# A change to a kernel

A Trainium2 kernel in raw Bass. Each change is traced through the code before it is run; then its result is given, and at the end why.

## The inputs

From the reference program:

~~~python
D_MODEL = 1024
BATCH = 1
SEQ = 2048
DEPTH = 1
DEC_BATCH = 8
DEC_SEQ = 1
PAST_LEN = 4096
PAGE_SIZE = 128
HEAD_DIM = 64
CONV_WIDTH = D_MODEL // 4
CONV_K = 3
FOX_WIDTH = D_MODEL // 2
FOX_HEADS = FOX_WIDTH // HEAD_DIM
MEM_WIDTH = D_MODEL // 4
MEM_HEADS = MEM_WIDTH // HEAD_DIM
MEM_LEN = 256
MIX_WIDTH = CONV_WIDTH + FOX_WIDTH + MEM_WIDTH
D_FF = -(-8 * D_MODEL // (3 * 256)) * 256
Q_BLOCK = 128
EPS = 1e-6
IN_SIZES = (CONV_WIDTH, CONV_WIDTH, CONV_WIDTH, FOX_WIDTH, FOX_WIDTH, FOX_WIDTH, FOX_HEADS, MEM_WIDTH)
IN_WIDTH = sum(IN_SIZES)
kernel_name = "hymba_conv_fox_memory_decode_step"
_drawn_inputs = setup_inputs
def setup_inputs(seed: int = 0) -> dict:
    key = jax.random.key(seed)
    ks = jax.random.split(key, 24)
    n_pages = PAST_LEN // PAGE_SIZE
    n_pool = (DEC_BATCH * n_pages * 5) // 4
    f32 = jnp.float32
    nrm = lambda k, shape, s=1.0: jax.random.normal(k, shape, f32) * s
    page_table = jax.random.permutation(ks[0], n_pool)[:DEC_BATCH * n_pages].reshape(DEC_BATCH, n_pages).astype(jnp.int32)
    return {
        "x_prompt": nrm(ks[1], (BATCH, SEQ, D_MODEL)),
        "x_sample": nrm(ks[2], (DEC_BATCH, DEC_SEQ, D_MODEL)),
        "mem_prompt": nrm(ks[3], (BATCH, MEM_LEN, D_MODEL)),
        "cache_k": nrm(ks[4], (DEPTH, n_pool, PAGE_SIZE, FOX_HEADS, HEAD_DIM)),
        "cache_v": nrm(ks[5], (DEPTH, n_pool, PAGE_SIZE, FOX_HEADS, HEAD_DIM)),
        "cache_logf": jax.nn.log_sigmoid(2.0 + nrm(ks[6], (DEPTH, n_pool, PAGE_SIZE, FOX_HEADS), 1.0)),
        "state_conv": nrm(ks[7], (DEPTH, DEC_BATCH, CONV_K - 1, CONV_WIDTH)),
        "cache_mem_k": nrm(ks[8], (DEPTH, DEC_BATCH, MEM_LEN, MEM_HEADS, HEAD_DIM)),
        "cache_mem_v": nrm(ks[9], (DEPTH, DEC_BATCH, MEM_LEN, MEM_HEADS, HEAD_DIM)),
        "page_table": page_table,
        "norm1_g": 1.0 + nrm(ks[10], (DEPTH, D_MODEL), 0.1),
        "w_in": nrm(ks[11], (DEPTH, D_MODEL, IN_WIDTH), D_MODEL ** -0.5),
        "b_f": 2.0 + nrm(ks[12], (DEPTH, FOX_HEADS), 0.5),
        "conv_w": nrm(ks[13], (DEPTH, CONV_K, CONV_WIDTH), CONV_K ** -0.5),
        "mem_norm_g": 1.0 + nrm(ks[14], (DEPTH, D_MODEL), 0.1),
        "w_mem_kv": nrm(ks[15], (DEPTH, D_MODEL, 2 * MEM_WIDTH), D_MODEL ** -0.5),
        "out_norm_g": 1.0 + nrm(ks[16], (DEPTH, MIX_WIDTH), 0.1),
        "w_out": nrm(ks[17], (DEPTH, MIX_WIDTH, D_MODEL), MIX_WIDTH ** -0.5),
        "norm2_g": 1.0 + nrm(ks[18], (DEPTH, D_MODEL), 0.1),
        "w_gate": nrm(ks[19], (DEPTH, D_MODEL, D_FF), D_MODEL ** -0.5),
        "w_up": nrm(ks[20], (DEPTH, D_MODEL, D_FF), D_MODEL ** -0.5),
        "w_down": nrm(ks[21], (DEPTH, D_FF, D_MODEL), D_FF ** -0.5),
        "final_norm_g": 1.0 + nrm(ks[22], (D_MODEL,), 0.1),
    }
def setup_inputs(seed=0):
    import zlib
    import numpy as np
    out = dict(_drawn_inputs(seed))
    spreads = {}
    factors = {}
    for name, (base, spread) in spreads.items():
        noise = np.random.default_rng([zlib.crc32(name.encode()), seed]).standard_normal(out[name].shape)
        drawn = base * np.exp(spread * noise) if base else spread * noise
        out[name] = __import__('jax').numpy.asarray(drawn.astype(out[name].dtype))
    for name, factor in factors.items():
        out[name] = (out[name] * factor).astype(out[name].dtype)
    return out
~~~

## The kernel

This version passes the check below. Parts that the changes do not touch are left out, as marked.

~~~python
import itertools
from collections import namedtuple
from contextlib import ExitStack, contextmanager
import concourse.bass as bass
from concourse import mybir
F32 = mybir.dt.float32
F32R = mybir.dt.float32r
I32 = mybir.dt.int32
U32 = mybir.dt.uint32
ALU = mybir.AluOpType
ACT = mybir.ActivationFunctionType
AX = mybir.AxisListType
# ... lines 13 to 15 left out
P = 128
D = 1024
SEQ = 2048
HD = 64
CW = 256
FW = 512
MW = 256
FH = FW // HD
MH = MW // HD
MEM = 256
DB = 8
PAGES = 32
D_FF = 2816
DT = D // P
NT = SEQ // P
QCH = 4
FT = D_FF // P
PAIRS = FT // 2
# ... lines 34 to 42 left out
BLK = 512
# ... lines 44 to 67 left out
def alloc(ctx, nc):
# ... lines 69 to 71 left out
    def sb(name, shape, dt=F32):
        return ctx.enter_context(nc.sbuf_tensor(own_name(name), shape, dt))
    def ps(name, shape, dt=F32):
        return ctx.enter_context(nc.psum_tensor(own_name(name), shape, dt))
# ... lines 76 to 115 left out
def project_all(nc, c, io, scratch, dec, shared, common, key_pages, last_page, first_head, y_first):
    W = 428
    NB = 6
    RAWS, SPLIT, XS, OUTS, KEYS = 3, 5, 5, 4, 4
# ... lines 120 to 211 left out
        sb, psum = alloc(ctx, nc)
        h_hi = (c.halves[:].rearrange("p (d t) -> p d t", d=DT // 2), sb("h_hi", [P, DT // 2, 8 * P], F32R))
        h_lo = sb("h_lo", [P, DT, 8 * P], F32R)
        at = RAWS * 2 * W
        raw = common[:, 0:at].rearrange("p (r n) -> p r n", r=RAWS)
        hi, lo = sb("w_hi", [P, SPLIT, 2 * W], F32R), sb("w_lo", [P, SPLIT, 2 * W], F32R)
# ... lines 218 to 229 left out
        head_of, before = sb("head_of", [P, FH]), sb("tile_before", [P, NT, FH])
# ... lines 231 to 245 left out
        ps = psum("ps_proj", [P, 4, BLK])
# ... lines 247 to 251 left out
        kept = shared.o_t.rearrange("p b (e c) -> p (b e) c", e=2)
# ... lines 253 to 852 left out
def attend(nc, c, a, io, scratch, dec, key_of, cache, last_page, y_first, first_root):
    LAG = 3
    BANKS = 3
# ... lines 856 to 863 left out
        for after, item in work:
# ... lines 865 to 920 left out
        part, at = row_cols(head, i)
# ... lines 922 to 946 left out
    with ExitStack() as ctx:
        sb, psum = alloc(ctx, nc)
# ... lines 949 to 954 left out
        with stage(nc, names) as (block, s):
# ... lines 956 to 1154 left out
            def _(pe):
# ... lines 1156 to 1204 left out
                for n in range(SLOTS_ALL):
# ... lines 1206 to 1223 left out
                    if u:
# ... lines 1225 to 1227 left out
                        for r in range(QCH):
                            mm = pe.matmul(out[:, r * HD:(r + 1) * HD], a.o_t[:, k % 2, r * P:(r + 1) * P], c.fold[:], start=True, stop=True)
# ... lines 1230 to 1238 left out
            def _(act):
                def first_square(m):
                    at, width = first_groups[m]
# ... lines 1242 to 1324 left out
            def _(dve):
# ... lines 1326 to 1349 left out
                for n in range(SLOTS_ALL):
# ... lines 1351 to 1383 left out
                    if u:
                        k, parity = chunk_index[u.head, u.ch], u.head % 2
                        part = slice(QCH * u.ch, QCH * u.ch + QCH)
# ... lines 1387 to 1393 left out
def combine(nc, c, io, scratch, dec, first, y_first, first_root, stock, lead):
    N = NT + 1
    SAMP = NT
# ... lines 1397 to 1416 left out
    with ExitStack() as ctx:
        sb, psum = alloc(ctx, nc)
        xn, gain_t = sb("x_normed", [P, D]), c.gain_t
        ss_x, rstd_x = sb("x_sum_squares", [P, N]), sb("x_rstd", [P, N])
        w_hi, w_lo = sb("wo_hi", [P, DT, D], F32R), sb("wo_lo", [P, DT, D], F32R)
# ... lines 1422 to 1433 left out
        at = 0
        rows, at = stock[:, at:at + PW], at + PW
        own, at = stock[:, at:at + 4 * MW].rearrange("p (r i n) -> p r i n", r=2, i=2), at + 4 * MW
        state, at = stock[:, at:at + 3 * CW].rearrange("p (k n) -> p k n", k=3), at + 3 * CW
        weighted, at = stock[:, at:at + 3 * CW].rearrange("p (k n) -> p k n", k=3), at + 3 * CW
        own_head, at = stock[:, at:at + MW], at + MW
        pick = stock[:, at:at + DB * DB].rearrange("p (a b) -> p a b", a=DB)
        at = S1 * PART
        fox_rows, at = stock[:, at:at + FW], at + FW
        new_value, at = stock[:, at:at + FW], at + FW
        last, at = stock[:, at:at + 2 * CW], at + 2 * CW
        last_u, at = stock[:, at:at + CW], at + CW
        u = stock[:, at:at + 3 * CW].rearrange("p (k n) -> p k n", k=3)
        at = PARTS_END
        gate, at = stock[:, at:at + 2 * CW].rearrange("p (k n) -> p k n", k=2), at + 2 * CW
# ... lines 1449 to 1462 left out
        with stage(nc, names) as (block, s):
            w_in = (s.w_in0, s.w_in1, s.w_in2, s.w_in3)
            conv_in, y_in, x_in = (s.conv_in0, s.conv_in1), (s.y_in0, s.y_in1, s.y_in2), (s.x_in0, s.x_in1, s.x_in2)
            stored, h_stored = (s.st0, s.st1, s.st2), (s.h_st0, s.h_st1)
# ... lines 1467 to 1575 left out
            def _(pool):
# ... lines 1577 to 1586 left out
                def ahead_combos(g, half):
                    b11, b12, b21, b22 = weight_blocks(first[:, g])
# ... lines 1589 to 1593 left out
                        pool.tensor_tensor(t["t1"], b12, b11, ALU.subtract).then_inc(s.t_step, 1)
                        pool.tensor_tensor(t["t3"], b22, b12, ALU.subtract)
                    else:
                        pool.wait_ge(s.t_step, 2 * g + 1)
                        pool.tensor_tensor(t["t2"], b22, t["t1"], ALU.subtract).then_inc(s.t_step, 1)
                        pool.wait_ge(s.t_step, 2 * g + 2)
                        pool.tensor_tensor(t["t4"], b21, t["t2"], ALU.subtract)
# ... lines 1601 to 1660 left out
            def _(act):
# ... lines 1662 to 1669 left out
                def square(k):
# ... lines 1671 to 1678 left out
                    for m, (at, width) in enumerate(groups):
                        done = act.activation(junk[:, at:at + width], y[k % 3][:, at:at + width], ACT.Square, accum_out=ss[:, k, m:m + 1])
                    done.then_inc(s.squared, 1)
                def normalise(k):
# ... lines 1683 to 1685 left out
                    for m, (at, width) in enumerate(groups):
                        done = act.activation(yn[k % 2][:, at:at + width], y[k % 3][:, at:at + width], ACT.Copy, scale=rstd[:, k, m:m + 1])
# ... lines 1688 to 1734 left out
            def _(dve):
# ... lines 1736 to 1785 left out
                def sample_conv():
# ... lines 1787 to 1791 left out
                    for back in range(3):
                        done = dve.tensor_tensor(weighted[0:DB, back, :], state[0:DB, 2 - back, :], conv_w[0:DB, back, :], ALU.mult)
# ... lines 1794 to 1855 left out
            def _(pe):
                def turn(k):
# ... lines 1858 to 1878 left out
                def mem_values(r):
# ... lines 1880 to 1883 left out
                    for i in range(2):
                        b = 2 * r + i
                        for t in range(2):
                            mm = pe.matmul(ps_m[0:MH, i, :], dec.mem_scores[:, (2 * b + t) * MH:(2 * b + t + 1) * MH], mem_v[:, b, t, :],
                                           start=(t == 0), stop=(t == 1))
                    mm.then_inc(s.m_made, 1)
                def own_sums(r):
# ... lines 1891 to 1893 left out
                    for i in range(2):
                        b = 2 * r + i
                        mm = pe.matmul(ps_s[0:DB, 0, :], pick[0:MH, b, :], own[0:MH, r % 2, i, :], start=(b == 0), stop=(b == DB - 1))
                    mm.then_inc(s.added, 1)
                def sample_products():
                    pe.wait_ge(s.y_lo, 2 * N)
                    for e in range(2):
                        cols = slice(e * BLK, (e + 1) * BLK)
                        out = ps_y[0:LOW_ROWS + DB, SAMP % 2, cols]
                        for d in range(DT):
# ... lines 1904 to 1910 left out
                            mm = pe.matmul(out, both, w_lo[:, d, cols], start=False, stop=(d == DT - 1))
                        mm.then_inc(s.made, 1)
                turn(0)
                for k in range(N):
# ... lines 1915 to 1919 left out
                    for d in range(DT):
                        if k == 0:
                            pe.wait_ge(s.w_lo, d + 1)
# ... lines 1923 to 1926 left out
                        if d == (4 if k else 6) and k + 1 < N:
                            turn(k + 1)
                        for e in range(2):
                            cols = slice(e * BLK, (e + 1) * BLK)
                            out = ps_y[0:rows_of(k), k % 2, cols]
                            y_hi, y_lo = y_part(k, 0, d, d + 1)[:, 0], y_part(k, 1, d, d + 1)[:, 0]
                            pe.matmul(out, y_hi, w_hi[:, d, cols], start=(d == 0), stop=False)
                            pe.matmul(out, y_hi, w_lo[:, d, cols], start=False, stop=False)
                            mm = pe.matmul(out, y_lo, w_hi[:, d, cols], start=False, stop=(d == DT - 1))
                    mm.then_inc(s.made, 1)
                    if k == 3:
                        pe.wait_ge(s.picked, DB + 1)
                        pe.wait_ge(s.summed, 1)
# ... lines 1940 to 1942 left out
                            own_sums(k - FIRST - 1)
                        if k < FIRST + ROUNDS:
                            mem_values(k - FIRST)
WIDTHS = (344, 344, 340)
PROMPT = (344, 344, 336)
BASES = (0, 344, 688)
STARTS = (0, 688, 1376)
COLUMNS = (0, 688, 1376)
# ... lines 1951 to 1958 stand in the diff
PARTS_END = 6 * PART
A11, A12, S3, A22, S1, S2 = range(6)
LAST_STORES = 16
LEAD = 9 * max(WIDTHS)
def second_combos(lead):
    return lead[:, D:D + 2 * DT * P].rearrange("p (c d n) -> p c d n", c=4, d=DT // 2)
def token_parts(stock):
    return stock[:, 0:PARTS_END].rearrange("p (i d t) -> p i d t", i=6, d=DT // 2)
def first_operands(halves):
    h, n = DT // 2, WIDTHS[0]
    both = halves[:].rearrange("p (s x) -> p s x", s=2)
# ... lines 1970 to 1972 left out
def sample_halves(halves):
    at = DT // 2 * (WIDTHS[0] + P)
    return halves[:, at:at + 2 * DT * DB]
def sample_tail(stock):
    at = PARTS_END + 2 * DT * P
# ... lines 1978 to 1980 left out
def down_halves(halves, j, pair):
    first, at = 8, 8 + 2 * j * P
    return halves[:, first:at].rearrange("p (k j t) -> p k j t", k=2, j=j), halves[:, at:at + 3 * j * pair + P - pair]
def weight_combos(stock):
    return stock[:, PARTS_END:PARTS_END + 2 * DT * P].rearrange("p (c d n) -> p c d n", c=4, d=DT // 2)
def load_tokens(sp, scratch, stock, sc, first_in, others_in):
    n, part = WIDTHS[sc], token_parts(stock)
    src = scratch.h2t.rearrange("(d p) t -> p d t", p=P)
    for dst, d, half in ((A11, 0, 0), (S3, 0, 1), (A22, DT // 2, 1), (A12, DT // 2, 0)):
        at = COLUMNS[sc] + half * n
        sp.dma_start(part[:, dst, :, 0:n], src[:, d:d + DT // 2, at:at + n]).then_inc(first_in if dst == A11 else others_in, 16)
# ... lines 1992 to 1998 left out
PASSES = ("m2", "m5", "m4", "m3", "m1", "m6", "m7")
# ... lines 2000 to 2005 left out
def down_buffers(stock):
    at = PILE * BLK
# ... lines 2008 to 2012 left out
def last_results(stock):
    return stock[:, PARTS_END:PARTS_END + 7 * max(WIDTHS)].rearrange("p (a t) -> p a t", a=7)
def down_rows(w_down):
    return w_down.rearrange("(j a p) n -> p a j n", a=2, p=P)
def gate_up(nc, c, io, scratch, raw, stock, lead):
    SC, ITEMS, M = len(WIDTHS), 2 * PAIRS, len(ORDER)
    N = SC * ITEMS
    W = max(WIDTHS)
    H = DT // 2
    with ExitStack() as ctx:
        sb, psum = alloc(ctx, nc)
# ... lines 2024 to 2046 stand in the diff
                return g % 2 == 1
            def out_of(g):
                return last_out[:, 3:7] if g == N - 1 else act_out
            def sums_of(g):
                return last_out[:, 0:3] if g == N - 1 else sil[:, 0:3]
            def stored_before(q):
                return 16 * sum(len(run_pieces(k // PAIRS)) for k in range(q))
            def all_but_sample(g):
                return PROMPT[g // ITEMS]
# ... lines 2056 to 2062 stand in the diff
                return ap.rearrange("p m d n -> p (m d) n")
            def h_part(m, low, n):
                return h_rest[low][:, m - 1, :, 0:n] if m else h_first[:, low, :, 0:n]
            def operands(b, name):
                if b == 0 and name == "b11":
                    return base_first[:, 0], base_first[:, 1]
                at = SLOT[name] if name in SLOT else BASE[b][name]
                return w_hi[b][:, at], w_lo[b][:, at]
            def s_combo(eng, sc, name):
                n = WIDTHS[sc]
                x = [part[:, i, :, 0:n] for i in range(6)]
                step = 4 * sc - 4
                if name == "s1":
                    eng.wait_ge(s.h_in, 48 * sc)
                    eng.wait_ge(s.a11_in, 16 * sc)
                    eng.tensor_tensor(x[S1], x[S3], x[A22], ALU.add).then_inc(s.s_step, 1)
                elif name == "s2":
                    eng.wait_ge(s.s_step, step + 1)
                    eng.tensor_tensor(x[S2], x[S1], x[A11], ALU.subtract).then_inc(s.s_step, 1)
                elif name == "s3":
                    eng.wait_ge(s.s_step, step + 2)
# ... lines 2084 to 2091 stand in the diff
                    if g >= N:
                        return
                    if g >= 3:
                        sp.wait_ge(s.b_lo, g - 2)
                    sp.wait_ge(s.d_lo, g - 1)
                    sp.dma_start(raw[:, g % 2], gate_up_weights(io, g)).then_inc(w_in[g % 2], 16)
                def tokens(sc):
                    sp.wait_ge(s.h_lo, M * sc - 1)
                    if sc == SC - 1:
                        sp.wait_ge(c.last_h, LAST_STORES)
                        sp.wait_ge(s.tail_out, 32)
                    load_tokens(sp, scratch, stock, sc, s.a11_in, s.h_in)
                def down_ahead():
                    pile, acts, _ = down_buffers(stock)
                    sp.wait_ge(s.h_lo, M * SC - 1)
                    for j in range(PILE):
                        sp.dma_start(pile[:, j, :], down_rows(io.w_down)[:, 0, j, 0:BLK]).then_inc(s.ahead, 16)
                    sp.dma_start(acts[0], scratch.act_c[KEPT.index(PASSES[0]), 0]).then_inc(s.ahead, 16)
                sp.wait_ge(c.last_x, 16)
                sp.dma_start(tail_x[0:DB * DT, :], scratch.x1[SEQ:TOKENS, :].rearrange("t (d n) -> (t d) n", d=DT)).then_inc(s.tail_in, 16)
                sp.wait_ge(s.tail_rooted, 1)
                sp.dma_start(scratch.root, tail_squares[0:DB]).then_inc(s.root_out, 16)
                for g in range(N):
                    if g == 1:
                        sp.wait_ge(s.root_out, 16)
                        sp.dma_start(tail_root, scratch.root.rearrange("t o -> o t").to_broadcast([P, DB])).then_inc(s.root_in, 16)
                    if g == 0 or is_up(g):
                        weights(g + 2)
                    if is_up(g):
                        weights(g + 3)
                    if g == 5:
                        sp.wait_ge(s.tail_step, 2)
                        h2t = scratch.h2t.rearrange("(d p) t -> p d t", p=P)
                        for half in range(2):
                            at = COLUMNS[-1] + half * WIDTHS[-1] + PROMPT[-1]
                            sp.dma_start(h2t[:, :, at:at + SHARE], tail_h[:, :, half * SHARE:(half + 1) * SHARE]).then_inc(s.tail_out, 16)
                    if g % ITEMS == 5 and g // ITEMS + 1 < SC:
                        tokens(g // ITEMS + 1)
                    if g == 2 * ITEMS + 9:
                        sp.wait_ge(s.stored, stored_before(2 * PAIRS))
                        sp.wait_ge(s.sum_stored, stored_before(2 * PAIRS))
                        down_ahead()
                    if is_up(g) and g < N - 1:
                        j = g % ITEMS // 2
                        sp.wait_ge(s.act, g // 2 + 1)
                        for p, at, t, n in run_pieces(g // ITEMS):
                            dst = scratch.act_c[0:3, p, :, j, at:at + n].rearrange("m p t -> p m t")
                            sp.dma_start(dst, sums_of(g)[:, :, t:t + n]).then_inc(s.sum_stored, 16)
# ... lines 2140 to 2148 left out
                sp.wait_ge(s.ahead, 16 * (PILE + 1))
            @block.gpsimd
            def _(pool):
                def combos(g):
                    if g >= N:
                        return
                    b11, b12, b21, b22 = weight_blocks(raw[:, g % 2])
                    t = {name: combo[:, SLOT[name]] for name in ("t1", "t2", "t3", "t4")}
                    pool.wait_ge(w_in[g % 2], 16 * (g // 2))
                    pool.wait_ge(s.t_lo, g)
                    pool.tensor_tensor(t["t1"], b12, b11, ALU.subtract).then_inc(s.t_step, 1)
                    pool.tensor_tensor(t["t3"], b22, b12, ALU.subtract)
                    pool.wait_ge(s.t_step, 2 * g - 3)
                    pool.tensor_tensor(t["t2"], b22, t["t1"], ALU.subtract).then_inc(s.t_step, 1)
                    pool.wait_ge(s.t_step, 2 * g - 2)
                    pool.tensor_tensor(t["t4"], b21, t["t2"], ALU.subtract).then_inc(s.t_made, 1)
                def base_lo(g):
                    if g >= N:
                        return
                    pool.wait_ge(s.b_hi, g + 1)
                    if g == 1:
                        pool.wait_ge(c.last_h, LAST_STORES)
                    b, hi, lo = raw[:, g % 2], w_hi[g % 2], w_lo[g % 2]
                    if g % 2:
                        at = BASE[1]["b11"]
                        pool.tensor_tensor(shape(lo[:, at:at + 2]), b[:, :, 0:P], shape(hi[:, at:at + 2]).bitcast(F32), ALU.subtract).then_inc(s.b_lo, 1)
                        return
                    at = BASE[0]["b21"]
                    pool.tensor_tensor(base_first[:, 1], b[:, 0:H, 0:P], base_first[:, 0].bitcast(F32), ALU.subtract)
                    pool.tensor_tensor(lo[:, at], b[:, H:DT, 0:P], hi[:, at].bitcast(F32), ALU.subtract).then_inc(s.b_lo, 1)
                pool.tensor_scalar(tail_squares[0:DB], tail_squares[0:DB], 1.0 / D, EPS, ALU.mult, ALU.add).then_inc(s.tail_var, 1)
                pool.wait_ge(s.tail_var, 1)
                pool.tensor_tensor(tail_squares[0:DB], tail_squares[0:DB], c.minus_half[0:DB], ALU.pow).then_inc(s.tail_rooted, 1)
                for g in range(N):
                    base_lo(g + 1)
                    combos(g + 2)
                    sc, i = g // ITEMS + 1, g % ITEMS
                    if sc < SC:
                        if i in (8, 12, 16):
                            s_combo(pool, sc, ("s1", "s2", "s3")[(i - 8) // 4])
                        if i == ITEMS - 1:
                            s_combo(pool, sc, "s4")
            @block.scalar
            def _(act):
                def combos_hi(g):
                    if g >= N:
                        return
                    if g >= 2:
# ... lines 2197 to 2203 stand in the diff
                    act.activation(shape(w_hi[g % 2][:, 0:4]), shape(combos_second if g == 1 else combo), ACT.Copy).then_inc(s.t_hi, 1)
                def base_hi(g):
                    if g >= N:
                        return
                    if g >= 2:
                        act.wait_ge(w_in[g % 2], 16 * (g // 2))
                        act.wait_ge(s.done, M * (g - 1))
                    if g == 1:
                        act.wait_ge(c.last_x, 16)
                    hi, b, at, last = w_hi[g % 2], raw[:, g % 2], BASE[g % 2]["b21"], BASE[g % 2]["b22"]
                    if g % 2:
                        act.activation(shape(hi[:, at - 1:at + 1]), b[:, :, 0:P], ACT.Copy)
                    else:
                        if g:
                            act.activation(base_first[:, 0], b[:, 0:H, 0:P], ACT.Copy)
                        act.activation(hi[:, at], b[:, H:DT, 0:P], ACT.Copy)
# ... lines 2220 to 2273 stand in the diff
                        return
                    dve.wait_ge(s.t_hi, g + 1)
                    dve.tensor_tensor(shape(w_lo[g % 2][:, 0:4]), shape(combos_second if g == 1 else combo), shape(w_hi[g % 2][:, 0:4]).bitcast(F32), ALU.subtract).then_inc(s.t_lo, 1)
                def base_lo(g):
                    if g >= N:
                        return
                    last, at = BASE[g % 2]["b22"], BASE[g % 2]["b21"]
                    dve.wait_ge(s.b_hi, g + 1)
                    if g == 0:
                        dve.tensor_tensor(w_lo[0][:, at], raw[:, 0, H:DT, 0:P], w_hi[0][:, at].bitcast(F32), ALU.subtract).then_inc(s.b_first, 1)
                        dve.wait_ge(c.last_x, 16)
                    dve.tensor_tensor(w_lo[g % 2][:, last], raw[:, g % 2, H:DT, P:2 * P], w_hi[g % 2][:, last].bitcast(F32), ALU.subtract).then_inc(s.d_lo, 1)
                def tokens_lo(sc, m):
                    n = WIDTHS[sc]
# ... lines 2288 to 2377 stand in the diff
            @block.tensor
            def _(pe):
                for g in range(N):
                    sc, i, n, b, q = g // ITEMS, g % ITEMS, width(g), g % 2, g // 2
                    if g:
                        pe.wait_ge(s.b_lo, g)
                    if g >= 2:
                        pe.wait_ge(s.t_lo, g + 1)
# ... lines 2386 to 2417 stand in the diff
    N, J = MS * TILES, PAIRS
    ENTRIES = MS * J
    HALF = (slice(0, 6), slice(6, J))
    QUARTER = (slice(0, 3), slice(3, 6), slice(6, 8), slice(8, J))
    SAMP, FOLD = (5, 6), 7
    SAMP_AT = 3
    SAMP_SETS = {"m2": (0, 2), "m4": (0, 1), "m5": (1, 2), "m3": (1, 0)}
    PAIR = 2 * DB
# ... lines 2426 to 2428 left out
    LEFT, RIGHT = slice(0, BLK), slice(BLK, D)
# ... lines 2430 to 2432 left out
    with ExitStack() as ctx:
        sb, psum = alloc(ctx, nc)
        acc = sb("acc", [P, 2, TILES, D])
        w_hi, w_lo = sb("wd_hi", [P, SLOTS_W, BLK], F32R), sb("wd_lo", [P, SLOTS_W, BLK], F32R)
        a_hi, samp = down_halves(c.halves, J, PAIR)
        a_lo = sb("act_lo", [P, 2, J, P], F32R)
# ... lines 2439 to 2444 left out
        at = PARTS_END + 7 * max(WIDTHS)
        rows = stock[:, at:at + BLK]
        ps = psum("ps_down", [P, 8, BLK])
        parts = samp[:, 0:3 * J * PAIR].rearrange("p (s j h t) -> p s j h t", s=3, j=J, h=2)
        names = ("d_in0 d_in1 d_in2 d_in3 d_in4 d_in5 d_in6 d_in7 d_in8 d_in9 stage_in0 stage_in1 stage_in2 combined w_hi w_lo w_used "
                 "a_in0 a_in1 a_hi a_lo gain_in x_in0 x_in1 x_in2 x_in3 x_in4 x_in5 x_in6 x_in7 "
                 "made res squared var rstd normed stored s_in zeroed folded s_sum s_hi s_lo s_made s_row s_fold s_res xs_in s_squared "
                 "s_var s_rstd s_normed s_stored left_squared left_gained left_var left_normed left_stored")
        with stage(nc, names) as (block, s):
# ... lines 2454 to 2606 left out
            def _(act):
# ... lines 2608 to 2638 left out
                for n in range(N):
# ... lines 2640 to 2642 left out
                    if n == 1:
                        act.wait_ge(s.s_sum, 1)
                        act.wait_ge(s.zeroed, 1)
                        for k in range(3):
                            done = act.activation(parts[:, k, :, 0, :], samp_raw[:, :, k], ACT.Copy)
# ... lines 2648 to 2672 left out
            def _(dve):
# ... lines 2674 to 2677 left out
                def piece_lo(n, i):
                    part = pieces(n)[i]
                    dve.wait_ge(s.a_hi, (pieces_through(n - 1) if n else 0) + i + 1)
                    dve.tensor_tensor(a_lo[:, n % 2, part], act_raw[n % 2][:, part], a_hi[:, n % 2, part].bitcast(F32), ALU.subtract).then_inc(s.a_lo, 1)
                def accumulate(n):
# ... lines 2683 to 2688 left out
                    for a, e, op in ADDED[PASSES[m]]:
                        to = acc[:, a, p, e * BLK:(e + 1) * BLK]
                        done = dve.tensor_tensor(to, to, ps[:, n % BANKS, :], op)
# ... lines 2692 to 2704 left out
                for n in range(N):
# ... lines 2706 to 2711 left out
                    if n == 1:
                        dve.wait_ge(s.s_hi, 1)
                        for k in range(3):
                            done = dve.tensor_tensor(parts[:, k, :, 1, :], samp_raw[:, :, k], parts[:, k, :, 0, :].bitcast(F32), ALU.subtract)
# ... lines 2716 to 2737 left out
            def _(pe):
                def sample_products(m, j):
# ... lines 2740 to 2742 left out
                    first, end = PASSES[m] in ("m2", "m5") and j == 0, PASSES[m] in ("m4", "m3") and j == J - 1
# ... lines 2744 to 2747 left out
                    mm = pe.matmul(ps[:, SAMP[e], :], samp[:, at:at + P], w_lo[:, slot, :], start=False, stop=end)
                    if end:
                        mm.then_inc(s.s_made, 1)
                for n in range(N):
# ... lines 2752 to 2754 left out
                    for j in range(J):
                        first, end, slot = j == 0, j == J - 1, (m * J + j) % SLOTS_W
# ... lines 2757 to 2764 left out
                        mm = pe.matmul(out, a_lo[:, n % 2, j, :], w_hi[:, slot, :], start=False, stop=end)
# ... lines 2766 to 2777 left out
def decoder_step(nc, io):
# ... lines 2779 to 2786 left out
    with ExitStack() as whole:
        sb, _ = alloc(whole, nc)
        ident, minus_half = sb("ident", [P, P]), sb("minus_half", [P, 1])
        common, stock = sb("common", [P, 4 * D]), sb("stock", [P, 12 * FW + 5 * D])
        first = common[:].rearrange("p (a d n) -> p a d n", a=2, d=DT)
# ... lines 2792 to 2799 left out
        c = group(halves=halves, gain_t=gain_t, mix_gain=mix_gain, ident=ident, minus_half=minus_half, ident_r=early_sb("ident_r", [P, P], F32R), causal_r=early_sb("causal_r", [P, P], F32R),
# ... lines 2801 to 2806 left out
                  last_h=whole.enter_context(nc.semaphore("last_h")), last_x=whole.enter_context(nc.semaphore("last_x")),
                  chunk_stored=tuple(whole.enter_context(nc.semaphore(f"chunk_stored{k}")) for k in range(NT // QCH)),
                  row_stored=tuple(whole.enter_context(nc.semaphore(f"row_stored{k}")) for k in range(2)),
# ... lines 2810 to 2880 left out
~~~

## The check

Each version is built for the chip and then run in the instruction-level simulator with its race detector on. The run must end, and the outputs must be finite and agree with the reference within bounds. A version can fail by a data race, a semaphore race, a deadlock, NaN or inf, wrong values, a read of memory that it has not written, or a refusal by the build. The simulator fills memory that was never written with NaN and refuses most reads of bytes that still belong to an earlier tile.

## Change 1, to the kernel above

~~~diff
--- before.py
+++ after.py
@@ -1951,8 +1951,10 @@
 SHARE = DB // 2
 PAIRED = SEQ // 2
 HALVES = ("a11", "a12", "a21", "a22")
-ORDER = ("b11", "t2", "t3", "t1", "b21", "t4", "b22")
-SLOT = {"t2": 0, "t3": 1, "t1": 2, "t4": 3}
+ORDER = ("b11", "t1", "t2", "b21", "t3", "b22", "t4")
+BANK = {"b11": 0, "t2": 0, "t3": 0, "t4": 0, "t1": 1, "b21": 2, "b22": 3}
+ADDS = {"t2": "b11", "t3": "t2", "t4": "t3"}
+SLOT = {"t1": 0, "t2": 1, "t3": 2, "t4": 3}
 BASE = ({"b21": 4, "b22": 5}, {"b11": 4, "b21": 5, "b22": 6})
 TOKENS = SEQ + DB
 PART = DT // 2 * max(WIDTHS)
@@ -2024,23 +2026,24 @@
         h_first, base_first = first_operands(c.halves)
         h_rest = sb("h_hi", [P, M - 1, H, W], F32R), sb("h_lo", [P, M - 1, H, W], F32R)
         tail_x, tail_h, tail_root, tail_squares = sample_tail(stock)
-        first = stock[:, 12 * FW + 5 * D - 2 * W:12 * FW + 5 * D].rearrange("p (b t) -> p b t", b=2)
+        at = 12 * FW + 5 * D
+        u2_even, p1 = stock[:, at - 2 * W:at - W], stock[:, at - W:at]
         part, combo = token_parts(stock), weight_combos(stock)
         w0_hi, w0_lo = sb("w0_hi", [P, M - 1, H, P], F32R), sb("w0_lo", [P, M - 1, H, P], F32R)
         w_hi, w_lo = (w0_hi, sb("w1_hi", [P, M, H, P], F32R)), (w0_lo, sb("w1_lo", [P, M, H, P], F32R))
-        u2 = sb("u2", [P, 2, W])
+        u2 = (u2_even, sb("u2_odd", [P, W])[:])
         act_out, sil = [lead[:, 4 * k * W:4 * (k + 1) * W].rearrange("p (a t) -> p a t", a=4) for k in range(2)]
         u3 = lead[:, 8 * W:9 * W]
         combos_second = second_combos(lead)
         last_out = last_results(stock)
         ps = psum("ps_gate_up", [P, 8, BLK])
-        source_of = (A11, S2, S3, S1, A12, A22, S2)
-        names = ("w_in0 w_in1 t_step t_made t_hi t_lo b_hi b_lo d_lo a11_in h_in s_step h_hi h_lo b_first done p1 u2 u3 u4 c22 c11 c21 c12 silu "
-                 "quarter summed act stored sum_stored s_stored ahead t2_hi t2_lo tail_in tail_var tail_rooted root_out root_in tail_turned tail_step tail_out")
+        source_of = (A11, S1, S2, A12, S3, A11, A22)
+        names = ("w_in0 w_in1 t_step t_made t_hi t_lo b_hi b_lo d_lo a11_in h_in s_step h_hi h_lo b_first done p1 u2 u3 u4 c22 c11 c12 silu "
+                 "quarter summed act stored sum_stored s_stored ahead t1_hi t1_lo tail_in tail_var tail_rooted root_out root_in tail_turned tail_step tail_out")
         with stage(nc, names) as (block, s):
             w_in = (s.w_in0, s.w_in1)
             def source(sc, m):
-                return part[:, source_of[m] if sc or m < M - 1 else A11, :, 0:WIDTHS[sc]]
+                return part[:, source_of[m], :, 0:WIDTHS[sc]]
             def width(g):
                 return WIDTHS[g // ITEMS]
             def is_up(g):
@@ -2056,7 +2059,7 @@
             def done(g, name):
                 return M * g + ORDER.index(name) + 1
             def product_bank(g, name):
-                return ps[:, (M * g + ORDER.index(name)) % 8, :]
+                return ps[:, 4 * (g % 2) + BANK[name], :]
             def product(g, name):
                 return product_bank(g, name)[:, 0:width(g)]
             def shape(ap):
@@ -2084,8 +2087,8 @@
                     eng.tensor_tensor(x[S3], x[A11], x[S3], ALU.subtract).then_inc(s.s_step, 1)
                 else:
                     eng.wait_ge(s.s_step, step + 3)
-                    eng.wait_ge(s.h_lo, M * sc + 1)
-                    eng.tensor_tensor(x[S2], x[A12], x[S2], ALU.subtract).then_inc(s.s_step, 1)
+                    eng.wait_ge(s.h_lo, M * sc)
+                    eng.tensor_tensor(x[A11], x[A12], x[S2], ALU.subtract).then_inc(s.s_step, 1)
             @block.sync
             def _(sp):
                 def weights(g):
@@ -2197,7 +2200,7 @@
                         act.wait_ge(s.t_made, g - 1)
                         act.wait_ge(s.done, M * (g - 1))
                     if g == 0:
-                        act.activation(w_hi[0][:, 0], combo[:, 0], ACT.Copy).then_inc(s.t2_hi, 1)
+                        act.activation(w_hi[0][:, 0], combo[:, 0], ACT.Copy).then_inc(s.t1_hi, 1)
                         tokens_hi(0, 1)
                         act.activation(shape(w_hi[0][:, 1:4]), shape(combo[:, 1:4]), ACT.Copy).then_inc(s.t_hi, 1)
                         return
@@ -2220,54 +2223,70 @@
                     act.activation(hi[:, last], b[:, H:DT, P:2 * P], ACT.Copy).then_inc(s.b_hi, 1)
                 def tokens_hi(sc, m):
                     n = WIDTHS[sc]
-                    if sc and m == 6:
-                        act.wait_ge(s.s_step, 4 * sc)
-                    elif sc and m == 0:
+                    name = ORDER[m]
+                    if sc and name == "b11":
                         act.wait_ge(s.a11_in, 16 * sc)
-                    elif sc and m in (4, 5):
+                    elif sc and name in ("b21", "t4"):
                         act.wait_ge(s.h_in, 48 * sc)
                     elif sc:
-                        act.wait_ge(s.s_step, 4 * sc - 4 + {1: 2, 2: 3, 3: 1}[m])
+                        act.wait_ge(s.s_step, 4 * sc - 4 + {"t1": 1, "t2": 2, "t3": 3, "b22": 4}[name])
                     if sc >= 1:
                         act.wait_ge(s.done, M * (ITEMS * sc - 1) + m + 1)
                     act.activation(h_part(m, 0, n), source(sc, m), ACT.Copy).then_inc(s.h_hi, 1)
+                def gated(g, which, ready):
+                    act.wait_ge(ready, g + 1)
+                    act.activation(sil[:, which, 0:width(g)], sil[:, which, 0:width(g)], ACT.Silu).then_inc(s.silu, 1)
                 combos_hi(0)
-                for m in (2, 3):
-                    tokens_hi(0, m)
+                tokens_hi(0, 2)
                 base_hi(0)
-                for m in range(4, M):
+                for m in range(3, M):
                     tokens_hi(0, m)
                 for g in range(N):
                     n, b = width(g), g % 2
+                    turn = g // ITEMS + 1 if g % ITEMS == ITEMS - 1 and g // ITEMS + 1 < SC else 0
                     if g + 1 < N:
                         base_hi(g + 1)
                     act.wait_ge(s.done, done(g, "b11"))
-                    if g >= 2:
-                        act.wait_ge(s.c11, g - 1)
-                    act.activation(first[:, b, 0:n], product(g, "b11"), ACT.Copy).then_inc(s.p1, 1)
+                    if g >= 1:
+                        act.wait_ge(s.c11, g)
+                    act.activation(p1[:, 0:n], product(g, "b11"), ACT.Copy).then_inc(s.p1, 1)
+                    if turn:
+                        tokens_hi(turn, 0)
                     if g + 1 < N:
                         combos_hi(g + 1)
+                    act.wait_ge(s.done, done(g, "t2"))
+                    if g == 0:
+                        act.wait_ge(s.t_lo, 2)
+                    if g == 1:
+                        act.wait_ge(c.last_h, LAST_STORES)
+                    if g >= 2:
+                        act.wait_ge(s.c12, g - 1)
+                    act.activation(u2[b][:, 0:n], product(g, "t2"), ACT.Copy).then_inc(s.u2, 1)
+                    if turn:
+                        for m in (1, 2):
+                            tokens_hi(turn, m)
+                    act.wait_ge(s.done, done(g, "t3"))
+                    if g >= 1:
+                        act.wait_ge(s.c22, g)
+                    act.activation(u3[:, 0:n], product(g, "t3"), ACT.Copy).then_inc(s.u3, 1)
+                    if turn:
+                        for m in range(3, M):
+                            tokens_hi(turn, m)
                     if is_up(g):
-                        if g % ITEMS == ITEMS - 1 and g // ITEMS + 1 < SC:
-                            for m in range(M):
-                                tokens_hi(g // ITEMS + 1, m)
                         continue
-                    act.wait_ge(s.c22, g + 1)
-                    act.activation(sil[:, 3, 0:n], sil[:, 3, 0:n], ACT.Silu).then_inc(s.silu, 1)
-                    act.wait_ge(s.c11, g + 1)
-                    act.activation(sil[:, 0, 0:n], sil[:, 0, 0:n], ACT.Silu).then_inc(s.silu, 1)
-                    act.wait_ge(s.c21, g + 1)
-                    act.activation(sil[:, 1, 0:n], sil[:, 1, 0:n], ACT.Silu).then_inc(s.silu, 1)
-                    act.wait_ge(s.c12, g + 1)
-                    act.activation(sil[:, 2, 0:n], sil[:, 2, 0:n], ACT.Silu).then_inc(s.silu, 1)
+                    gated(g, 0, s.c11)
+                    gated(g, 3, s.c22)
+                    gated(g, 2, s.c12)
+                    act.wait_ge(s.done, done(g, "t4"))
+                    act.activation(sil[:, 1, 0:n], product(g, "t4"), ACT.Silu).then_inc(s.silu, 1)
             @block.vector
             def _(dve):
                 def combos_lo(g):
                     if g >= N:
                         return
                     if g == 0:
-                        dve.wait_ge(s.t2_hi, 1)
-                        dve.tensor_tensor(w_lo[0][:, 0], combo[:, 0], w_hi[0][:, 0].bitcast(F32), ALU.subtract).then_inc(s.t2_lo, 1)
+                        dve.wait_ge(s.t1_hi, 1)
+                        dve.tensor_tensor(w_lo[0][:, 0], combo[:, 0], w_hi[0][:, 0].bitcast(F32), ALU.subtract).then_inc(s.t1_lo, 1)
                         tokens_lo(0, 1)
                         dve.wait_ge(s.t_hi, 1)
                         dve.tensor_tensor(shape(w_lo[0][:, 1:4]), shape(combo[:, 1:4]), shape(w_hi[0][:, 1:4]).bitcast(F32), ALU.subtract).then_inc(s.t_lo, 1)
@@ -2288,90 +2307,94 @@
                     dve.wait_ge(s.h_hi, M * sc + m)
                     dve.tensor_tensor(h_part(m, 1, n), source(sc, m), h_part(m, 0, n).bitcast(F32), ALU.subtract).then_inc(s.h_lo, 1)
                 def quarter(g, name, base, which, read):
-                    n, b, q = width(g), g % 2, g // 2
+                    n, q = width(g), g // 2
                     dst = (out_of(g) if is_up(g) else sil)[:, which, 0:n]
                     dve.wait_ge(s.done, done(g, name))
                     dve.tensor_tensor(dst, base, product(g, name), ALU.add).then_inc(read, 1)
                     if is_up(g):
                         dve.wait_ge(read, g + 1)
-                        dve.wait_ge(s.silu, 4 * q + {3: 1, 0: 2, 1: 3, 2: 4}[which])
+                        dve.wait_ge(s.silu, 4 * q + {0: 1, 3: 2, 2: 3}[which])
                         dve.tensor_tensor(dst, dst, sil[:, which, 0:n], ALU.mult).then_inc(s.quarter, 1)
+                def last_quarter(g):
+                    n, q = width(g), g // 2
+                    dve.wait_ge(s.done, done(g, "t4"))
+                    dve.wait_ge(s.silu, 4 * q + 4)
+                    dve.tensor_tensor(out_of(g)[:, 1, 0:n], product(g, "t4"), sil[:, 1, 0:n], ALU.mult).then_inc(s.quarter, 1)
                 def act_sums(g, which):
                     n, kept, q = width(g), all_but_sample(g), g // 2
                     a11, a21, a12, a22 = [out_of(g)[:, k, 0:n] for k in range(4)]
                     one, two, five = [sums_of(g)[:, k, 0:n] for k in range(3)]
-                    dve.wait_ge(s.quarter, 4 * q + {0: 2, 1: 3, 2: 4}[which])
+                    dve.wait_ge(s.quarter, 4 * q + {0: 2, 2: 3, 1: 4}[which])
                     if which == 0:
                         dve.tensor_tensor(one, a11, a22, ALU.add)
                     elif which == 1:
                         dve.tensor_tensor(two, a21, a22, ALU.add).then_inc(s.summed, 1)
-                        dve.wait_ge(s.summed, 2 * q + 1)
-                        dve.tensor_tensor(a21[:, 0:kept], a21[:, 0:kept], a11[:, 0:kept], ALU.subtract)
+                        dve.wait_ge(s.summed, 2 * q + 2)
+                        dve.tensor_tensor(a21[:, 0:kept], a21[:, 0:kept], a11[:, 0:kept], ALU.subtract).then_inc(s.act, 1)
                     else:
                         dve.tensor_tensor(five, a11, a12, ALU.add).then_inc(s.summed, 1)
-                        dve.wait_ge(s.summed, 2 * q + 2)
-                        dve.tensor_tensor(a12[:, 0:kept], a12[:, 0:kept], a22[:, 0:kept], ALU.subtract).then_inc(s.act, 1)
+                        dve.wait_ge(s.summed, 2 * q + 1)
+                        dve.tensor_tensor(a12[:, 0:kept], a12[:, 0:kept], a22[:, 0:kept], ALU.subtract)
                 def sample_turned():
-                    by_row = product_bank(1, "t3")[:, BLK - DB * DT:].rearrange("p (t d) -> p d t", t=DB)
+                    by_row = product_bank(1, "b21")[:, BLK - DB * DT:].rearrange("p (t d) -> p d t", t=DB)
                     dve.wait_ge(s.tail_turned, 1)
+                    dve.wait_ge(s.done, done(1, "b21"))
                     dve.tensor_tensor(tail_h, by_row, c.gain_t[:].unsqueeze(2).to_broadcast([P, DT, DB]), ALU.mult).then_inc(s.tail_step, 1)
                 def sample_scaled():
                     dve.wait_ge(s.root_in, 16)
                     dve.wait_ge(s.tail_step, 1)
                     dve.tensor_tensor(tail_h, tail_h, tail_root.unsqueeze(1).to_broadcast([P, DT, DB]), ALU.mult).then_inc(s.tail_step, 1)
                 combos_lo(0)
-                for m in (2, 3):
-                    tokens_lo(0, m)
+                tokens_lo(0, 2)
                 base_lo(0)
-                for m in range(4, M):
+                for m in range(3, M):
                     tokens_lo(0, m)
                 for g in range(N):
                     n, b, q = width(g), g % 2, g // 2
                     turn = g // ITEMS + 1 if g % ITEMS == ITEMS - 1 and g // ITEMS + 1 < SC else 0
-                    dve.wait_ge(s.p1, g + 1)
-                    dve.wait_ge(s.done, done(g, "t2"))
+                    if turn:
+                        tokens_lo(turn, 0)
                     if g == 0:
                         dve.wait_ge(c.last_h, LAST_STORES)
-                    dve.tensor_tensor(u2[:, b, 0:n], product(g, "t2"), first[:, b, 0:n], ALU.add).then_inc(s.u2, 1)
                     if g + 1 < N:
                         combos_lo(g + 1)
                         base_lo(g + 1)
-                    dve.wait_ge(s.done, done(g, "t3"))
+                    dve.wait_ge(s.u2, g + 1)
+                    dve.wait_ge(s.done, done(g, "t1"))
+                    dve.tensor_tensor(u2[b][:, 0:n], u2[b][:, 0:n], product(g, "t1"), ALU.add).then_inc(s.u4, 1)
+                    if turn:
+                        tokens_lo(turn, 1)
                     if g == 1:
                         sample_turned()
-                    dve.wait_ge(s.u2, g + 1)
-                    if g == 0:
-                        dve.wait_ge(s.t_lo, 2)
-                    dve.tensor_tensor(u3[:, 0:n], u2[:, b, 0:n], product(g, "t3"), ALU.add).then_inc(s.u3, 1)
-                    if turn:
-                        tokens_lo(turn, 0)
-                    dve.wait_ge(s.u3, g + 1)
                     if is_up(g):
                         dve.wait_ge(s.stored, stored_before(q))
                         if g // ITEMS == SC - 1:
                             dve.wait_ge(s.s_stored, 16 * (q - (SC - 1) * PAIRS))
+                    else:
+                        dve.wait_ge(s.sum_stored, stored_before(q))
+                    if g == 0:
+                        dve.wait_ge(s.t_lo, 2)
+                    dve.wait_ge(s.p1, g + 1)
+                    quarter(g, "b21", p1[:, 0:n], 0, s.c11)
+                    if turn:
+                        tokens_lo(turn, 2)
+                    dve.wait_ge(s.u3, g + 1)
                     quarter(g, "t1", u3[:, 0:n], 3, s.c22)
-                    dve.tensor_tensor(u2[:, b, 0:n], u2[:, b, 0:n], product(g, "t1"), ALU.add).then_inc(s.u4, 1)
-                    if turn:
-                        tokens_lo(turn, 1)
-                    if not is_up(g):
-                        dve.wait_ge(s.sum_stored, stored_before(q))
-                    quarter(g, "b21", first[:, b, 0:n], 0, s.c11)
                     if is_up(g):
                         act_sums(g, 0)
                     if turn:
-                        tokens_lo(turn, 2)
-                    quarter(g, "t4", u3[:, 0:n], 1, s.c21)
-                    if is_up(g):
-                        act_sums(g, 1)
-                    if turn:
                         tokens_lo(turn, 3)
                     dve.wait_ge(s.u4, g + 1)
-                    quarter(g, "b22", u2[:, b, 0:n], 2, s.c12)
+                    quarter(g, "b22", u2[b][:, 0:n], 2, s.c12)
                     if is_up(g):
                         act_sums(g, 2)
                     if turn:
-                        for m in range(4, M):
+                        tokens_lo(turn, 4)
+                    if is_up(g):
+                        last_quarter(g)
+                        act_sums(g, 1)
+                    if turn:
+                        for m in range(5, M):
                             tokens_lo(turn, m)
                     if g == 2:
                         sample_scaled()
@@ -2386,32 +2409,34 @@
                         pe.wait_ge(s.d_lo, g + 1)
                     for m, name in enumerate(ORDER):
                         if g == 0 and m in (1, 2):
-                            pe.wait_ge(s.t2_lo if m == 1 else s.t_lo, 1)
+                            pe.wait_ge(s.t1_lo if m == 1 else s.t_lo, 1)
                         if g == 0 and name == "b21":
                             pe.wait_ge(s.b_first, 1)
                         if g == 0 and name == "b22":
                             pe.wait_ge(s.d_lo, 1)
-                        if g == 1 and name == "t2":
+                        if g == 1 and name == "t1":
                             pe.wait_ge(s.t_lo, 2)
                         if g == 1 and name == "b22":
                             pe.wait_ge(s.d_lo, 2)
                         if i == 0 and (sc or m):
                             pe.wait_ge(s.h_lo, M * sc + m)
-                        if g == 1 and name == "t3":
+                        if g == 1 and name == "b21":
                             pe.wait_ge(s.tail_in, 16)
                             pe.transpose(product_bank(g, name)[:, BLK - DB * DT:], tail_x[0:DB * DT, :], c.ident[0:DB * DT, 0:DB * DT]).then_inc(s.tail_turned, 1)
-                        if m == 0 and g >= 2:
-                            pe.wait_ge(s.c12, g - 1)
-                        if m >= 1:
-                            pe.wait_ge((s.p1, s.u2, s.u3, s.u4, s.c11, s.c21)[m - 1], g)
+                        if name in ADDS:
+                            pe.wait_ge({"t2": s.p1, "t3": s.u2, "t4": s.u3}[name], g + 1)
+                        elif g >= 2 and name == "b11":
+                            pe.wait_ge(*((s.quarter, 2 * g - 4 + 2) if is_up(g) else (s.silu, 2 * g)))
+                        elif g >= 2:
+                            pe.wait_ge({"t1": s.c22, "b21": s.c11, "b22": s.c12}[name], g - 1)
                         acc = product(g, name)
                         all_hi, all_lo = operands(b, name)
                         h_hi, h_lo = h_part(m, 0, n), h_part(m, 1, n)
                         for d in range(H):
                             a_hi, a_lo = all_hi[:, d, :], all_lo[:, d, :]
-                            pe.matmul(acc, a_hi, h_hi[:, d, :], start=d == 0, stop=False)
-                            pe.matmul(acc, a_hi, h_lo[:, d, :], start=False, stop=False)
-                            mm = pe.matmul(acc, a_lo, h_hi[:, d, :], start=False, stop=d == H - 1)
+                            pe.matmul(acc, a_hi, h_hi[:, d, :], start=d == 0 and name not in ADDS, stop=False, skip_group_check=name in ADDS)
+                            pe.matmul(acc, a_hi, h_lo[:, d, :], start=False, stop=False, skip_group_check=name in ADDS)
+                            mm = pe.matmul(acc, a_lo, h_hi[:, d, :], start=False, stop=d == H - 1, skip_group_check=name in ADDS)
                         mm.then_inc(s.done, 1)
 def down(nc, c, io, scratch, common, stock):
     MS, TILES, SLOTS_W, STAGES, BANKS = len(PASSES), PAIRED // P, 14, 3, 5
~~~

### Trace

1. The hunks, in order.
- Constants: new `ORDER`, `BANK`, `ADDS`, `SLOT`.
- Buffers: `first` splits into `u2_even` and `p1`; `u2_odd` is new; `source_of` changes; `c21` goes; `t2_*` becomes `t1_*`.
- `source` loses its special case.
- `product_bank` becomes `4*(g%2)+BANK[name]`.
- `s4` writes `A11` and waits on `h_lo >= M*sc`.
- ScalarE: copies b11, t2, t3 from bank 0 or 4 into `p1`, `u2[b]`, `u3`; new silu order; last silu reads PSUM.
- VectorE: reordered quarters, `last_quarter`, `sample_turned` on the b21 bank.
- TensorE: t2, t3, t4 accumulate without `start`; new bank waits.

2. Algebra. `p1`=P(b11). Bank 0 then holds u2=p1+P(t2), u3=u2+P(t3), c21=u3+P(t4). VectorE forms u4=u2+P(t1), c11=p1+P(b21), c22=u3+P(t1), c12=u4+P(b22): the old sums. Pairings: b11:A11, t1:S1, t2:S2, b21:A12, t3:S3, t4:A22, b22:s4. For sc=0 b22 used `A11` before and does now. For sc≥1 s4=`A12-S2` lands in `A11`, which b22 reads. The line that picks the slots in `combo` for g=0 and in `combos_second` is left out; `combos` uses `SLOT[name]`, as `operands` does.

3. Accumulation bits. b11 starts with `start=True` at d=0; t2..t4 add in the same bank and columns 0:n. The `start` matmuls of t1, b21, b22 hit banks 1–3 (5–7 for odd g). The Trainium skill, "PSUM — Partial Sum Buffer", says a first matmul clears bits only in its own bank, ScalarE accesses leave the bits alone, and a synchronised mid-group read is allowed. The chain adds correctly. The transpose at g=1 writes columns 448:512 of bank 6, before b21 starts there on columns 0:344.

4. Bank 0/4 between PE and ScalarE. t2 waits `p1>=g+1`, t3 `u2>=g+1`, t4 `u3>=g+1`; each copy waits its `done`. Reuse at g≥2: even g waits `silu>=2g`; g=2 needs 4, the t4 silu of g=0, the fourth. Odd g waits `quarter>=2g-2`; g=3 needs 4, `last_quarter(1)`; g=65 needs 128, `last_quarter(63)` (q=31, 4·31+4=128). Closed.

5. Banks 1–3. Only VectorE reads them. t1 bank: u4 add, then the c22 quarter; PE waits `c22>=g-1`, the later read of g-2. b21 waits `c11`, b22 waits `c12`, both `g-1`. `sample_turned` waits `tail_turned` and `done(1,"b21")`=11, and precedes c11(1), which gates b21 at g=3. The u4 read is ordered before PE's overwrite through c22 being a later instruction on the in-order VectorE queue; the old code relied on similar chains, but here c22's quarter has no wait on `u4`. The PSUM page calls this queue strict FIFO; the overwrite comes two trips later, and c12(g-2) waited `u4>=g-1`. PE at g waits `d_lo>=g+1` (g≥2), from `base_lo(g)` issued in trip g-1, after that `u4` wait. Closed.

6. `p1`, `u2`, `u3`. `p1` write waits `c11>=g`; `u3` write waits `c22>=g`, its only reader now; `u2[b]` waits `c12>=g-1`. VectorE waits `u2`, `p1`, `u3`, `u4` at g+1. Closed.

7. Aliasing. `at`=11264, W=344: `u2_even` is stock 10576:10920, `p1` 10920:11264, the bytes of old `first`. PART=1376, PARTS_END=8256, `combo` 8256:10304, tail from 10304. `last_results` is 8256:10664, overlapping `u2_even` at 10576:10664 (row 6, columns 2320+ of 2408; row 6 spans 10320:10664, written 0:340 at g=65). Old `first[:,0]` had the same overlap. Row 6 is `out_of(65)[:,3]`, written by c22(65) on VectorE. Last `u2_even` access: read by c12(64) on VectorE; ScalarE waited `c12>=65` before silu 4q+3, but c22(65) first waits `u3>=66`, issued by ScalarE after that wait. Closed. `u2_odd` and `u3`: at g=0 `u3` (lead 2752:3096) overlaps `combos_second` (1024:3072); ScalarE waits `t_lo>=2` just before the u2 copy, which covers it. `u2_odd` replaces part of `u2`; its first write waits `last_h`. `u2_even` at g=0 is written by ScalarE onto bytes ScalarE wrote before as `first[:,0]`; `p1` at g=0 now writes old `first[:,1]`, formerly first written at g=1. By then `base_hi(1)` has waited `last_x>=16`. Whether the earlier stage still reads stock 10920:11264 lies in lines left out.

8. Deadlock at g=0. ScalarE: p1, `combos_hi(1)` gives `t_hi`=2, waits `t_lo>=2`. VectorE: waits `last_h`, `combos_lo(1)` gives `t_lo`=2. PE t2 needs `h_lo>=2` and `t_lo>=1`, given in the prologue. `h_lo` counts from m=1 at sc=0, so `M*sc+m` marks operand m, and the prologue keeps m ascending. General g: `combos_hi(g+1)` waits `done>=M*g` and `t_made>=g`, neither depending on t2(g). `base_hi(g+1)` likewise. No cycle.

9. Turn, g=21, sc=1. ScalarE `tokens_hi(1,m)` waits `done>=147+m+1`. Order: p1, hi0, `combos_hi(22)`, u2 (done t2=150), hi1, hi2, u3 (needs `c22>=21`, from g=20), hi3..6; hi6 waits done 154, t4, which needs `u3`, already issued. hi5 (b22) needs `s_step>=4`: s4 on GpSimd waits `h_lo>=7`, that is `tokens_lo(1,0)`, first in VectorE's trip 21, needing `h_hi>=7` from hi0. GpSimd before s4 runs `base_lo(22)` (`b_hi>=23`, issued at the top of trip 21) and `combos(23)` (`t_lo>=23`, `combos_lo(22)`, after hi0 and `combos_hi(22)`). VectorE's `tokens_lo(1,2)` needs hi2, before `u3` wait; `tokens_lo(1,3)` needs hi3; lo5, lo6 last. No cycle. s4 overwrites `A11` after lo0, which waited on hi0, and after `s_step>=3`. Token loads wait `h_lo>=M*sc-1`, all of the previous set.

10. Silu and act counts. Silu order 0,3,2,1 gives 1,2,3,4, matching `{0:1,3:2,2:3}` and `4q+4`. Quarter order 0,3,2,1 matches `{0:2,2:3,1:4}`; `summed` order five, two matches 2q+1, 2q+2.

11. Writes into `sil`. `one` overwrites sil0 after `quarter>=4q+2`; `five` sil2 after +3; `two` sil1 after +4. At even g, does ScalarE's write to sil1 race the store of sums? It follows its wait `c11>=g+1`, and VectorE waited `sum_stored` before c11. sil3 was read by up g-1's mult; the c22 write at g follows the `sum_stored` wait, whose DMAs waited `act`, after `quarter>=4q+4`. Closed.

12. Same-engine hazards in `act_sums`. `a12 -= a22` carries no increment; `act` fires on the later `a21` op on the same in-order queue, the shape the old code had with roles swapped. Nothing on VectorE reads a12 after. `one` reads a22 unmodified. `a21 -= a11` waits `summed>=2q+2` after `two` read a21.

13. Legality. `last_quarter` has one PSUM input; the silu reads PSUM, legal for ScalarE. SBUF shrinks by 1376 bytes.

14. No fault follows from the printed lines. The riskiest access is t2..t4 accumulating into bank 0/4 between ScalarE reads, closed by `pe.wait_ge({"t2": s.p1, "t3": s.u2, "t4": s.u3}[name], g + 1)`. Residual doubt: the early `p1` write and the g=0 combo slots, both resting on lines left out. A pass is expected.

Verdict before the run: it passes the check (chance of passing: 75 in 100).

### Result

The version passed the check. It also gave the right result on a Trainium2 chip.

## Why change 1 passed

A near version failed with a data race:

~~~text
PsumBankConflict: PSUM bank conflict (core 0): DVE READ(ps_gate_up_102) and the earlier PE WRITE(ps_gate_up_102) both use PSUM bank 6, partitions 0-31, and nothing orders them: the earlier instruction is PE instruction #7117 and engine DVE is only synchronized with PE instructions through #7105.
Prior Instruction I-28789 :  PE Matmult out=[dt.float32@ps_gate_up_102_set+3072:[[4096, 128], [1, 344]]] in=[dt.float32r@h_hi_95_set+3784:[[8256, 128], [1, 344]], dt.float32r@w1_lo_100_set+2944:[[3584, 128], [1, 128]]] start_tensor_calc=False stop_tensor_calc=True tile_size=(128, 128) tile_position=(0, 0)  update:S[done]++1
[cut]
~~~

From that version to this one:

~~~diff
--- before.py
+++ after.py
@@ -2339,4 +2339,5 @@
                     by_row = product_bank(1, "b21")[:, BLK - DB * DT:].rearrange("p (t d) -> p d t", t=DB)
                     dve.wait_ge(s.tail_turned, 1)
+                    dve.wait_ge(s.done, done(1, "b21"))
                     dve.tensor_tensor(tail_h, by_row, c.gain_t[:].unsqueeze(2).to_broadcast([P, DT, DB]), ALU.mult).then_inc(s.tail_step, 1)
                 def sample_scaled():
~~~

The easiest place to break was PSUM bank 6, which is `product_bank(1, "b21")` = 4·1 + 2. At g = 1 TensorE transposes the sample rows into columns 448:512 of that bank. It then issues the 12 b21 matmuls into columns 0:344. `sample_turned` reads 448:512 on VectorE, and `tail_turned` covers the transpose alone.

The Trainium skill, "PSUM — Partial Sum Buffer", gives the rule: two engines on one bank and quadrant collide even at disjoint columns. The line `dve.wait_ge(s.done, done(1, "b21"))`, value 7 + 3 + 1 = 11, holds the read until those matmuls complete.

The near version lacked that wait, and its message fits. Output offset 3072 = 6·512 is bank 6. `w1_lo` offset 2944 = 5·512 + 3·128 is slot `BASE[1]["b21"]` at d = 3. `h_hi` offset 3784 = 2·1376 + 3·344 is m = 3, d = 3. So I-28789 is the last b21 matmul. #7117 − #7105 = 12, which matches the 12 b21 matmuls issued after the transpose. In the printed VectorE code only `sample_turned` and the b21 quarter read bank 6, and the quarter waits on `done` first, so the reader is `sample_turned`.

In the original kernel the transpose used the t3 bank, and `dve.wait_ge(s.done, done(g, "t3"))` stood just before `sample_turned()`. The new order dropped that cover, because the b21 quarter's `done` wait now comes after the call. The near version on a chip: not run.

The trace in hindsight. Step 5 held the deciding line: "`sample_turned` waits `tail_turned` and `done(1,"b21")`=11". It listed that wait without asking about the bank conflict it prevents. Step 14 ranked the accumulation chain in banks 0 and 4 as the riskiest access instead.

Steps 2 and 7 rested on left-out lines: the g = 0 `combo` slots and the early `p1` write. Right values in the simulator and on the chip settle the slots. The race detector raised nothing on `p1`. Step 12 rested on queue order and on the old code's shape.

To carry over. When a change reorders a VectorE stream or moves a small PSUM result into spare columns of a product's bank, check that its read is ordered against every matmul issued into that bank and quadrant, not only behind its own producer. A wait that used to stand just before the call may have moved after it.
